# A change to a kernel

A Trainium2 kernel in Tile. Each change is traced through the code before it is run; then its result is given, and at the end why.

## The inputs

From the reference program:

~~~python
D_MODEL = 1024
BATCH = 1
SEQ = 512
DEPTH = 1
MEM_LEN = 256
HEAD_DIM = 64
NSA_HEADS = 8
NSA_KV_HEADS = 2
NSA_GROUP = NSA_HEADS // NSA_KV_HEADS
SB_HEADS = 8
MIX_WIDTH = (NSA_HEADS + SB_HEADS) * HEAD_DIM
CMP_LEN = 32
CMP_STRIDE = 16
CMP_HIDDEN = 256
SEL_BLOCK = 64
SEL_TOPK = 16
WINDOW = 512
Q_BLOCK = 128
ROT_DIM = HEAD_DIM // 4
ROPE_THETA = 500000.0
MEM_HEADS = 4
D_FF = 2816
NORM_EPS = 1e-6
NEG = -1e30
FORCE_SCORE = 1e4
KV_W = NSA_KV_HEADS * HEAD_DIM
IN_SPLITS = [NSA_HEADS * HEAD_DIM, KV_W, KV_W, KV_W, KV_W, KV_W, KV_W, NSA_HEADS * 3,
             SB_HEADS * HEAD_DIM, SB_HEADS * HEAD_DIM, SB_HEADS * HEAD_DIM]
IN_COLS = sum(IN_SPLITS)
kernel_name = "hymba_nsa_stickbreak_macaron_memory"
~~~

The reference program's inputs, by name, type and shape:

~~~text
x: float32 [1, 512, 1024]
mem: float32 [1, 256, 1024]
positions: int32 [1, 512]
ffn1_norm: float32 [1, 1024]
ffn1_wg: float32 [1, 1024, 2816]
ffn1_wu: float32 [1, 1024, 2816]
ffn1_wd: float32 [1, 2816, 1024]
mix_norm: float32 [1, 1024]
w_in: float32 [1, 1024, 2840]
nsa_q_norm: float32 [1, 64]
nsa_kc_norm: float32 [1, 64]
nsa_ks_norm: float32 [1, 64]
nsa_kw_norm: float32 [1, 64]
cmp_pos_k: float32 [1, 32, 64]
cmp_w1_k: float32 [1, 2048, 256]
cmp_w2_k: float32 [1, 256, 64]
cmp_pos_v: float32 [1, 32, 64]
cmp_w1_v: float32 [1, 2048, 256]
cmp_w2_v: float32 [1, 256, 64]
w_out: float32 [1, 1024, 1024]
mem_x_norm: float32 [1, 1024]
mem_kv_norm: float32 [1, 1024]
mem_wq: float32 [1, 1024, 256]
mem_wk: float32 [1, 1024, 256]
mem_wv: float32 [1, 1024, 256]
mem_q_norm: float32 [1, 64]
mem_k_norm: float32 [1, 64]
mem_wo: float32 [1, 256, 1024]
ffn2_norm: float32 [1, 1024]
ffn2_wg: float32 [1, 1024, 2816]
ffn2_wu: float32 [1, 1024, 2816]
ffn2_wd: float32 [1, 2816, 1024]
~~~

## The kernel

This version passes the check below. Parts that the changes do not touch are left out, as marked.

~~~python
import numpy as np
from contextlib import ExitStack
import concourse.bass as bass
import concourse.tile as tile
from concourse import mybir
F32 = mybir.dt.float32
F32R = mybir.dt.float32r
I32 = mybir.dt.int32
AF = mybir.ActivationFunctionType
OP = mybir.AluOpType
AX = mybir.AxisListType
P = 128
T = 512
D = 1024
ND = D // P
DFF = 2816
NF = DFF // P
MEM = 256
HD = 64
# ... lines 20 to 29 left out
BANKS = {"mm": 2, "at": 5, "sm": 1}
NRAW, NW = 4, 15
KEPT = {"wn": 0, "mq": 0, "mo": 0}
# ... lines 33 to 37 left out
C_ID, C_ONE, C_BD, C_ROT = (i * P for i in range(4))
C_CMA = 4 * P
C_CMK = C_CMA + NT * 32
C_FRQ = C_CMK + NT * 32
N_CONST = C_FRQ + 1
R_ID, R_TRI, R_NONE, R_SBM, R_NSM = (i * P for i in range(5))
G_F1, G_MIX, G_MX, G_MKV, G_F2, G_Q, G_KC, G_KS, G_KW, G_MQ, G_MK = 0, 8, 16, 24, 32, 40, 41, 42, 43, 44, 45
# ... lines 45 to 51 stand in the diff
UNITS = [("1g", NF), ("1u", NF), ("1d", ND * len(GROUPS)), ("vs", 4), ("sq", 4), ("sk", 4), ("ks", 1), ("kw", 1), ("vg", 4),
         ("kc", 1), ("vc", 1), ("qn", 4), ("ws", 4), ("mk", 2), ("mv", 2), ("wn", 4), ("mq", 2), ("mo", 2),
         ("2g", NF), ("2u", NF), ("2d", ND * len(GROUPS))]
UNIT_AT = {n: sum(k for _, k in UNITS[:i]) for i, (n, _) in enumerate(UNITS)}
MIDDLE = """sb_proj.1 sb_values nsa_values sb_proj.0 sb_head.0.1 rope sb_head.0.0 nsa_key.1 nsa_key.0 sb_head.1.0 sb_proj.2
sb_head.2.0 sb_head.2.1 sb_proj.3 sb_head.3.0 cmp_mlp.0 cmp_mlp.1 cmp_keys mem_norm sb_head.3.1 cmp_values nsa_query.1
nsa_query.2 nsa_query.3 nsa_query.0 nsa_scores.0.1 nsa_compressed.0 nsa_out.0.1 sb_head.1.1 wout_sb nsa_scores.1.0
nsa_compressed.1 nsa_scores.1.1 nsa_out.1.1 mem_keys nsa_scores.0.0 mem_values nsa_out.0.0 nsa_out.1.0 wout_nsa.0
mem_query.0.0 mem_head.0.0.1 mem_query.0.1 mem_head.0.0.0 nsa_compressed.2 mem_head.0.1.1 mem_head.0.1.0 mem_out.0
right.0.0 nsa_scores.2.1 right.0.1 nsa_scores.2.0 right.0.3 right.0.2 nsa_compressed.3 gate.12 nsa_out.2.1 gate.10
nsa_scores.3.0 nsa_scores.3.1 gate.14 nsa_out.2.0 nsa_out.3.1 nsa_out.3.0 gate.13 gate.1 wout_nsa.1 mem_query.1.1
mem_query.1.0 mem_head.1.0.1 gate.16 gate.11 mem_head.1.0.0 mem_head.1.1.1 mem_head.1.1.0 gate.20 mem_out.1 gate.9
right.1.2 gate.17 gate.19 right.1.0 right.1.1 gate.8 right.1.3 gate.15 gate.6 gate.21 gate.18"""
FREQS = np.float32(500000.0) ** (-np.arange(0, 16, 2, dtype=np.float32) / np.float32(16))
def _constants():
    c = np.zeros((P, N_CONST), np.float32)
    r = np.arange(P)
    c[:, C_ID:C_ID + P] = np.eye(P)
# ... lines 70 to 91 left out
    __slots__ = ("idx", "eng", "call", "calls", "ns", "deps", "users", "tiles", "new", "table", "port", "nbytes", "columns", "prio", "part", "missing",
                 "ready", "start", "end")
class Planner:
# ... lines 95 to 107 left out
    def __init__(self, tc):
# ... lines 109 to 111 left out
        self.ops = []
        self.slots = {}
# ... lines 114 to 118 left out
        self.first = {}
        self.bias = 0
        self.part = 0
        self.after = None
    def tile(self, t, tag, bufs, psum=False, keep=0):
        n = t.tensor.name
        self.slots[n] = tag
        self.limit[tag] = bufs
        self.keep[tag] = keep
        if psum:
            self.psum.add(n)
        return t
    def box(self, ap):
# ... lines 132 to 137 left out
        width = 1 + sum(abs(s) * (k - 1) for s, k in dims[1:])
        return n, p0, p0 + dims[0][1], c0, c0 + width
    def cost(self, eng, method, out, ins, args, kw):
        n = 1
        for s in out.shape[1:]:
            n *= s
# ... lines 144 to 151 stand in the diff
        if eng == "vector":
            if method == "reciprocal":
                return 65 + 6.3 * n
            if method == "tensor_reduce":
# ... lines 156 to 159 left out
            fast = method in ("tensor_copy", "tensor_scalar", "memset") and not src_psum
            return 65 + (0.52 if fast else 1.04) * n
        if eng == "gpsimd":
            return 60 + (2.3 if method == "tensor_tensor" else 1.16) * n
        return 50
    def shares(self, eng, method, ins):
        if eng == "gpsimd":
            return method != "memset"
# ... lines 168 to 170 left out
        return wide >= (1 if method in ("tensor_copy", "tensor_scalar") else 2)
    def on(self, kind, method, *args):
        calls = []
        for e in ENGINES[kind].split():
            a = args
            if method == "scale":
                out, src, factor = args
                a = (out, src, factor, 1.0, OP.mult, OP.mult)
            if method == "abs":
                out, src = args
                if e == "scalar":
# ... lines 182 to 187 stand in the diff
                calls.append((e, "activation", (out, src, AF.Copy), {}))
            else:
                calls.append((e, "activation", (out, src, AF.Copy), {"scale": factor}))
        self.add_any(calls)
    def add(self, eng, method, args, kw):
        self.add_any([(eng, method, args, kw)])
    def add_any(self, calls):
        op = Op()
        op.idx = len(self.ops)
        op.part = self.part
        op.prio = op.idx + self.bias
        op.calls = {}
        op.port = {}
        for eng, method, args, kw in calls:
            out = args[0]
            ins = [a for a in args[1:] if hasattr(a, "tensor")]
            ins += [a for k, a in kw.items() if k != "accum_out" and hasattr(a, "tensor")]
            op.calls[eng] = (method, args, kw, self.cost(eng, method, out, ins, args, kw))
            op.port[eng] = self.shares(eng, method, ins)
        eng, method, args, kw = calls[0]
        out = args[0]
        ins = [a for a in args[1:] if hasattr(a, "tensor")]
        ins += [a for k, a in kw.items() if k != "accum_out" and hasattr(a, "tensor")]
# ... lines 211 to 223 left out
        op.deps, op.users, op.tiles, op.new = set() if self.after is None else {self.after}, [], [], []
        for aps, write in ((ins, False), (outs, True)):
            for ap in aps:
                n, p0, p1, c0, c1 = self.box(ap)
                acc = self.access.setdefault(n, [])
                keep = []
                for a in acc:
                    i, w, q0, q1, d0, d1 = a
                    over = q0 < p1 and p0 < q1 and d0 < c1 and c0 < d1
                    if over and (write or w) and i != op.idx:
                        op.deps.add(i)
                    if not (write and p0 <= q0 and q1 <= p1 and c0 <= d0 and d1 <= c1):
                        keep.append(a)
                keep.append((op.idx, write, p0, p1, c0, c1))
                self.access[n] = keep
                if n in self.slots and n not in op.tiles:
                    op.tiles.append(n)
                    self.uses[n] = self.uses.get(n, 0) + 1
                    if n not in self.first:
                        self.first[n] = op.idx
                        op.new.append(n)
        self.ops.append(op)
    def order(self):
        for op in self.ops:
            for d in op.deps:
                self.ops[d].users.append(op.idx)
        hold = {}
        for _ in range(TRIES):
            out = self.attempt(hold)
            if out is not None:
                return out
        raise RuntimeError("the plan is stuck")
# ... lines 256 to 264 stand in the diff
        for op in ops:
            for n in op.new:
                waiting.setdefault(self.slots[n], []).append(op.idx)
        head = {t: 0 for t in waiting}
        started = [False] * len(ops)
        engines = ("tensor", "scalar", "vector", "gpsimd", "sync")
        heaps = {e: [] for e in engines}
        busy = {e: 0.0 for e in engines}
        events = []
        def push(op):
            for e in op.calls:
                heapq.heappush(heaps[e], (op.prio, op.idx))
        for op in ops:
            if op.missing == 0:
                push(op)
        table, dma_free, now, out = "e", 0.0, 0.0, []
        columns = {}
        port = {}
        def fits(op):
            if op.new and op.part in hold and not started[hold[op.part]]:
                return False
            need = {}
            for n in op.new:
                need[self.slots[n]] = need.get(self.slots[n], 0) + 1
            for t, k in need.items():
                w = waiting[t]
                while head[t] < len(w) and started[w[head[t]]]:
                    head[t] += 1
                if w[head[t]] != op.idx:
                    if t in BANKS and free["t2"] < ROOM:
                        return False
                    if self.keep[t] is not None:
                        k += self.keep[t]
                    else:
                        i = head[t]
                        while w[i] != op.idx and k <= free[t]:
                            k += not started[w[i]]
                            i += 1
                if free[t] < k:
                    return False
            return True
        while len(out) < len(ops):
            for e in engines:
                while busy[e] <= now:
                    skipped, got = [], None
                    while heaps[e]:
                        item = heapq.heappop(heaps[e])
                        if started[item[1]]:
                            continue
                        if fits(ops[item[1]]) and (not ops[item[1]].port[e] or port.get(e, 0) <= now):
                            got = ops[item[1]]
                            break
                        skipped.append(item)
                        if len(skipped) > SKIP:
                            break
                    for item in skipped:
                        heapq.heappush(heaps[e], item)
                    if got is None:
                        break
                    op = got
                    started[op.idx] = True
                    for n in op.new:
                        free[self.slots[n]] -= 1
                    op.eng = e
                    op.call = op.calls[e][:3]
                    ns = op.calls[e][3]
                    if op.table is not None and op.table != table:
                        table = op.table
                        ns += self.TABLE_NS
                    if e == "tensor":
                        tick = int(now / self.TICK_NS)
                        if columns.get(tick - 1, 0) < self.TICK_COLUMNS:
                            ns *= 2
                        columns[tick] = columns.get(tick, 0) + op.columns
# ... lines 339 to 345 left out
                    heapq.heappush(events, (op.end, 0, op.idx))
                    if op.end != busy[e]:
                        heapq.heappush(events, (busy[e], 2, op.idx))
                    out.append(op)
# ... lines 350 to 363 stand in the diff
                if kind == 0:
                    op = ops[i]
                    for n in op.tiles:
                        left[n] -= 1
                        if left[n] == 0:
                            heapq.heappush(events, (now + self.FREE_NS, 3, self.slots[n]))
                    for u in op.users:
                        v = ops[u]
# ... lines 372 to 382 left out
                elif kind == 1:
                    push(ops[i])
                elif kind == 3:
                    free[i] += 1
                if events and events[0][0] <= now:
                    _, kind, i = heapq.heappop(events)
# ... lines 389 to 400 left out
    def emit(self, op):
        method, args, kw = op.call
        return getattr(getattr(self.nc, op.eng), method)(*args, **kw)
class Kernel:
    def __init__(self, ctx, tc, xT, memT, pos, gains, const, conste, ws, wraw, pe, w2, out):
# ... lines 406 to 411 left out
        self.cp = ep(tc.tile_pool(name="const", bufs=1))
        self.wp = ep(tc.tile_pool(name="weights", bufs=3))
        self.sp = ep(tc.tile_pool(name="big", bufs=NBIG))
        self.mp = ep(tc.tile_pool(name="small", bufs=4))
# ... lines 416 to 421 left out
    def t2(self, dt=F32, shape=(P, T)):
        t = self.sp.tile(list(shape), dt, tag="t2", name=self.name("t"))
        return self.nc.tile(t, "t2", NBIG, keep=KEEP)
    def ps(self, tag="mm", shape=(P, T)):
        bufs = BANKS[tag]
        t = self.pp.tile(list(shape), F32, tag=tag, name=self.name("p"), bufs=bufs)
        return self.nc.tile(t, tag, bufs, psum=True)
    def small(self, shape, tag="s", bufs=4):
        t = self.mp.tile(list(shape), F32, tag=tag, name=self.name("s"), bufs=bufs)
        return self.nc.tile(t, tag, bufs)
    def wtile(self, tag, dt, bufs, shape=(P, T)):
        t = self.wp.tile(list(shape), dt, tag=tag, name=self.name(tag), bufs=bufs)
        return self.nc.tile(t, tag, bufs, keep=None)
# ... lines 435 to 437 left out
        raw = self.wtile("raw", F32, NRAW, (P, 1024))
# ... lines 439 to 442 left out
    def wsplit(self, src, tile=None):
        nc = self.nc
        w = src.shape[-1]
        hi, lo = [self.wtile("w", F32R, NW)[:, :w] if tile is None else tile(F32R)[:, :w] for _ in range(2)]
# ... lines 447 to 452 left out
        raw = self.load(name, i)
# ... lines 454 to 462 left out
        raw = self.wtile("raw", F32, NRAW, (P, 1024))
        self.nc.sync.dma_start(raw, self.wraw[i])
        return raw
    def mm3(self, out, w, x, first, last):
        nc = self.nc
        nc.tensor.matmul(out, w[0], x[0], start=first, stop=False, skip_group_check=True)
        nc.tensor.matmul(out, w[0], x[1], start=False, stop=False, skip_group_check=True)
        nc.tensor.matmul(out, w[1], x[0], start=False, stop=last, skip_group_check=True)
    def split(self, src, hi, lo, kind="copy"):
# ... lines 472 to 477 stand in the diff
        y, t = self.t2()[:pn, :w], self.t2()[:pn, :w]
        nc.scalar.activation(t, ps, AF.Ln, bias=self.eps[:pn], scale=1.0 / n)
        nc.scalar.activation(y, t, AF.Exp, scale=-0.5)
        nc.scalar.activation(t, y, AF.Square, scale=n ** -0.5)
        nc.vector.scalar_tensor_tensor(t, ps, n * EPS, t, OP.add, OP.mult)
        nc.vector.scalar_tensor_tensor(out, t, -3.0, y, OP.add, OP.mult)
    def setup(self):
# ... lines 485 to 488 left out
        self.one = self.cp.tile([P, 1], F32, name="one")
# ... lines 490 to 495 left out
        ps = self.ps("sm")[:, :P]
        for _ in range(NWARM):
            nc.tensor.matmul(ps, zero, zero, start=True, stop=True)
        nc.sync.dma_start(self.g, self.gains_d)
        self.x = [self.t2() for _ in range(ND)]
        raw = self.ahead["1g", 0] = self.wtile("raw", F32, NRAW, (P, 1024))
# ... lines 502 to 504 left out
        for d in range(1, ND):
            nc.sync.dma_start(self.x[d], self.xT[d])
            if d == 4:
                raw = self.ahead["1u", 0] = self.wtile("raw", F32, NRAW, (P, 1024))
# ... lines 509 to 515 stand in the diff
        nc.vector.tensor_scalar(self.gh[:, G_MQ - G_Q:G_MQ - G_Q + 1], self.g[:, G_MQ:G_MQ + 1], -0.5 * HD ** -0.5,
                                None, OP.mult)
        nc.vector.tensor_scalar(self.gm, self.g[:, :G_Q], -0.5, None, OP.mult)
        e = self.wtile("raw", F32, NRAW, (P, 1024))
        nc.sync.dma_start(e[:, :5 * P], self.conste_d)
        nc.scalar.activation(self.cr, e[:, :5 * P], AF.Copy)
    def norm_block(self, src, gcol, hi, lo, acc, first):
        nc = self.nc
        g = self.g[:, gcol:gcol + 1]
        nc.scalar.activation(hi, src, AF.Copy, scale=g)
        nc.vector.scalar_tensor_tensor(lo, src, g, hi.bitcast(F32), OP.mult, OP.subtract)
        self.square(src, acc, first)
    def square(self, src, acc, first):
        nc = self.nc
        if first:
            nc.scalar.activation(acc, src, AF.Square)
        else:
            sq = self.t2()[:, :src.shape[-1]]
            nc.scalar.activation(sq, src, AF.Square)
            nc.on("norm", "tensor_tensor", acc, acc, sq, OP.add)
    def norm_rstd(self, acc, out):
        w = acc.shape[-1]
        ps = self.ps("sm")[:, :w]
        self.nc.tensor.matmul(ps, self.c[:, C_ONE:C_ONE + P], acc, start=True, stop=True)
        self.rstd(ps, D, out)
    def norm_x(self, gcol):
        hs = []
        acc = self.t2()
# ... lines 544 to 550 left out
    def proj(self, ps, u, hs, first=True, last=True):
# ... lines 552 to 572 left out
        pu = self.ps("at")
# ... lines 574 to 609 left out
        for src, n0, n1 in ((t12, "t1", "t2"), (t34, "t3", "t4")):
# ... lines 611 to 614 left out
    def prod(self, ps, w, B, b, first=True):
# ... lines 616 to 621 left out
        raw = self.load(k + "g", f)
# ... lines 623 to 629 left out
    def wino_up(self, k, f, B, a, gt=None):
# ... lines 631 to 640 left out
        early = gt is not None
        X, Y, Z = self.ps("mm")[:, :H], self.ps("at"), self.ps("at")[:, :H]
        u2, u3 = [self.wtile("half", F32, NHALF, (P, H)) for _ in range(2)]
# ... lines 644 to 674 left out
        raw = self.load(k + "d", c * ND + j, n * P)
        u = [self.wsplit(raw[:, i * P:min(i + 4, n) * P]) for i in range(0, n, 4)]
        ps = self.ps("mm" if j % 2 else "at")
# ... lines 678 to 680 left out
        for part in FEED.split():
# ... lines 682 to 688 left out
    def pair(self):
        return self.t2(F32R), self.t2(F32R)
    def rope_tables(self):
# ... lines 692 to 721 left out
        nc.scalar.activation(k, a, AF.Sin, scale=0.5)
        nc.vector.tensor_tensor(k, k, k, OP.mult)
        nc.vector.tensor_scalar(self.C, k, -2.0, 1.0, OP.mult, OP.add)
    def head_norm(self, src, gcol, dst, rope=None):
        nc = self.nc
        w = src.shape[-1]
        sq = self.t2()[:, :w]
        nc.scalar.activation(sq, src, AF.Square)
        ps = self.ps("sm")[:, :w]
        nc.tensor.matmul(ps, self.c[:, C_BD:C_BD + P], sq, start=True, stop=True)
        r = self.t2()[:, :w]
        self.rstd(ps, HD, r)
        g = self.gh[:, gcol - G_Q:gcol - G_Q + 1]
        if rope is None:
            nc.vector.scalar_tensor_tensor(dst, src, g, r, OP.mult, OP.mult)
            return
        nc.vector.scalar_tensor_tensor(src, src, g, r, OP.mult, OP.mult)
        t = self.t2()[:, :w]
        nc.on("rope", "tensor_tensor", t, src, rope[1], OP.mult)
        pr = self.ps("sm")[:, :w]
        nc.tensor.matmul(pr, self.c[:, C_ROT:C_ROT + P], t, start=True, stop=True)
        nc.on("rope", "tensor_tensor", src, src, rope[0], OP.mult)
        nc.vector.tensor_tensor(dst, pr, src, OP.add)
    def rcol(self, r, n):
# ... lines 746 to 753 stand in the diff
    def v_evac(self, ps, col, dst):
        nc = self.nc
        src = ps.rearrange("p (h d) -> p h d", d=HD)
        nc.scalar.activation(dst[:, :, 0, :], src, AF.Copy, scale=col)
        nc.vector.scalar_tensor_tensor(dst[:, :, 1, :], src, col, dst[:, :, 0, :].bitcast(F32), OP.mult, OP.subtract)
    def sb_values(self, hs, col):
        V = []
        for t, ps in self.token_proj(hs, "vs", T, ["at"] * 4):
            v = []
            for i in range(2):
                v.append(self.t2(F32R).rearrange("p (h a d) -> p h a d", a=2, d=HD))
                self.v_evac(ps[:, i * 256:(i + 1) * 256], col[:, t:t + 1], v[i])
            V.append(v)
        return V
    def sb_proj(self, hs, r, b):
        nc = self.nc
        qk = []
        for which in range(2):
            u = self.unit(("sq", "sk")[which], b)
            ps = self.ps()
            self.proj(ps, u, hs)
            t = self.t2()
            if which == 0:
# ... lines 777 to 785 stand in the diff
        cr = self.cr
        banks = [self.ps("at") for _ in range(3)]
        place = [(0, 0), (1, 0), (2, 0), (1, 384)]
        used = [T, T, 256]
        def reg(kt, q0):
            b, c = place[kt]
# ... lines 792 to 798 stand in the diff
        sh, sl = [], []
        for b in range(3):
            w = used[b]
            t = self.t2()[:, :w]
            nc.on("abs", "abs", t, banks[b][:, :w])
            nc.scalar.activation(t, t, AF.Exp, scale=-1.0)
            nc.scalar.activation(t, t, AF.Ln, bias=1.0)
            nc.vector.scalar_tensor_tensor(t, banks[b][:, :w], 0.0, t, OP.max, OP.add)
            hi, lo = self.t2(F32R)[:, :w], self.t2(F32R)[:, :w]
            self.split(t, hi, lo, "pool copy")
            sh.append(hi)
            sl.append(lo)
        for kt in reversed(range(NT)):
            for k2 in reversed(range(kt, NT)):
                b, c = place[k2]
                w = cr[:, R_TRI:R_TRI + P] if k2 == kt else cr[:, R_NONE:R_NONE + P]
                for s in (sh, sl):
                    nc.tensor.matmul(reg(kt, k2), w, s[b][:, c:c + (NT - k2) * P], start=False,
                                     stop=(k2 == kt and s is sl), skip_group_check=True)
# ... lines 818 to 824 left out
        acc = self.ps("at")
        for kt in range(NT):
# ... lines 827 to 833 left out
    def cmp_mlp(self, ps, r, ui, pei):
        nc = self.nc
        A = self.wtile("raw", F32, NRAW, (P, 2, T))
        nc.sync.dma_start(A[:, :, T - 16:], self.pe_d[pei])
        for g in range(2):
            gp = slice(g * HD, (g + 1) * HD)
            nc.vector.scalar_tensor_tensor(A[:HD, g, :T - 16], ps[gp, :T - 16], -0.5, r[gp, :T - 16], OP.mult, OP.mult)
            nc.vector.scalar_tensor_tensor(A[HD:, g, :T - 16], ps[gp, 16:], -0.5, r[gp, 16:], OP.mult, OP.mult)
        po = [self.ps("at") for _ in range(2)]
# ... lines 843 to 849 left out
        hid = []
        for m in range(2):
# ... lines 852 to 863 left out
            nc.vector.tensor_scalar(t, t, 1.0, None, OP.add)
            nc.vector.reciprocal(t, t)
            nc.vector.tensor_tensor(h, h, t, OP.mult)
            hid.append(h)
        return hid
    def cmp_keys(self, hid):
        nc = self.nc
        nc.after = len(nc.ops) - 1
        ps = self.ps("sm")
        for m in range(2):
            nc.tensor.matmul(ps[:, :64], self.w2[:, m, :P], hid[m].rearrange("p g n -> p (g n)"),
# ... lines 875 to 881 left out
        for g in range(2):
            nc.vector.tensor_copy(rc[:, g * 32:g * 32 + 31], self.C[:, 31::16])
            nc.vector.tensor_copy(rs[:, g * 32:g * 32 + 31], self.S[:, 31::16])
# ... lines 885 to 903 stand in the diff
                nc.tensor.matmul(ps[:32, :HD], hid[m][:, g], self.w2[:, m, P:], start=(m == 0), stop=(m == 1))
            v = self.t2(F32R)
# ... lines 906 to 925 stand in the diff
        nc.scalar.activation(t[:, :256], t[:, :256], AF.Exp)
        nc.on("compressed", "tensor_tensor", tv, tv, mk[:, None, :].to_broadcast([P, 8, 32]), OP.mult)
        sm = self.small([P, 8], tag="sm")
        nc.vector.tensor_reduce(sm, tv, AX.X, OP.add)
        nc.vector.tensor_scalar(sm, sm, 1e-30, None, OP.max)
        nc.vector.reciprocal(sm, sm)
        gv = gates[:, qt].rearrange("p (g b r) -> p b g r", g=2, b=4)
# ... lines 933 to 950 stand in the diff
                nc.vector.tensor_reduce(nm, s[:, :w], AX.X, OP.max, negate=True)
                i = br * 4 + b
                at = i * w % (T // w * w)
                if at == 0:
                    t = self.t2()
                p = t[:, at:at + w]
                nc.scalar.activation(p, s[:, :w], AF.Exp, bias=nm, accum_out=sums[:, i:i + 1])
                ps_all.append(p)
# ... lines 959 to 963 left out
        for i in range(8):
            nc.on("softmax", "scale", ps_all[i], ps_all[i], sums[:, i:i + 1])
        return ps_all
    def nsa_out(self, qt, g, tv, ps_all, V, vc, o):
# ... lines 968 to 980 stand in the diff
                for b in range(4):
                    nc.tensor.transpose(pt[:, b * P:(b + 1) * P], ps_all[br * 4 + b][:, kt * P:(kt + 1) * P],
                                        self.c[:, C_ID:C_ID + P])
                hi, lo = self.t2(F32R), self.t2(F32R)
                self.evac_split(pt, hi, lo)
                v = V[kt][:, br * 2 + g].rearrange("p a d -> p (a d)")
                last = kt == qt and br == 1
                nc.tensor.matmul(acc, v, hi, start=False, stop=False, skip_group_check=True)
                nc.tensor.matmul(acc, v, lo, start=False, stop=last, skip_group_check=True)
        t2 = self.t2()
        nc.scalar.activation(t2[:HD], acc[HD:], AF.Copy)
        nc.vector.tensor_tensor(o[gp], acc[:HD].rearrange("p (b q) -> p b q", b=4),
                                t2[:HD].rearrange("p (b q) -> p b q", b=4), OP.add)
    def evac_split(self, ps, hi, lo):
        nc = self.nc
        nc.scalar.activation(hi, ps, AF.Copy)
        nc.vector.tensor_tensor(lo, ps, hi.bitcast(F32), OP.subtract)
    def mem_norm(self):
        nc = self.nc
        hi = [self.t2(F32R) for _ in range(4)]
        lo = [self.t2(F32R) for _ in range(4)]
        hs = [(hi[d // 2][:, d % 2 * MEM:(d % 2 + 1) * MEM], lo[d // 2][:, d % 2 * MEM:(d % 2 + 1) * MEM])
              for d in range(ND)]
        acc = self.t2()[:, :MEM]
        for d in range(ND):
            m = self.t2()[:, :MEM]
            nc.sync.dma_start(m, self.memT[d])
            self.norm_block(m, G_MKV + d, hs[d][0], hs[d][1], acc, d == 0)
        r = self.t2()[:, :MEM]
        self.norm_rstd(acc, r)
        return hs, r
    def mem_keys(self, hs, r):
        nc = self.nc
        k = []
        for b in range(2):
            u = self.unit("mk", b)
            ps = self.ps()[:, :MEM]
            self.proj(ps, u, hs)
            t = self.t2()[:, :MEM]
# ... lines 1020 to 1028 stand in the diff
        V = []
        for t, ps in self.token_proj(hs, "mv", MEM, ["mm"] * 2):
            v = self.t2(F32R).rearrange("p (h a d) -> p h a d", a=2, d=HD)
            self.v_evac(ps, col[:, t:t + 1], v)
            V.append(v)
        return V
    def mem_query(self, hs, r, b):
        nc = self.nc
        w = r.shape[-1]
        ps = self.ps()[:, :w]
        self.proj(ps, self.unit_of("mq", b), hs)
# ... lines 1040 to 1056 stand in the diff
        sm = self.small([P, 2], tag="msm")
        p = self.t2()
        for i in range(2):
            nc.scalar.activation(p[:, i * MEM:(i + 1) * MEM], sv[:, i], AF.Exp, bias=nm[:, i:i + 1],
                                 accum_out=sm[:, i:i + 1])
        nc.vector.reciprocal(sm, sm)
        for i in range(2):
            pi = p[:, i * MEM:(i + 1) * MEM]
            nc.on("softmax", "scale", pi, pi, sm[:, i:i + 1])
        pt = self.ps("at")
        for kt in range(2):
            for i in range(2):
                nc.tensor.transpose(pt[:, kt * HT + i * P:kt * HT + (i + 1) * P],
                                    p[:, i * MEM + kt * P:i * MEM + (kt + 1) * P], self.c[:, C_ID:C_ID + P])
        hi, lo = self.t2(F32R), self.t2(F32R)
        self.evac_split(pt, hi, lo)
        a = self.ps("at")[:, :HT]
        for kt in range(2):
            v = V[kt].rearrange("p a d -> p (a d)")
            nc.tensor.matmul(a, v, hi[:, kt * HT:(kt + 1) * HT], start=(kt == 0), stop=False)
            nc.tensor.matmul(a, v, lo[:, kt * HT:(kt + 1) * HT], start=False, stop=(kt == 1))
        t2 = self.t2()[:, :HT]
        nc.scalar.activation(t2[:HD], a[HD:], AF.Copy)
        nc.vector.tensor_tensor(ot[hp], a[:HD], t2[:HD], OP.add)
    def mem_out(self, o, half, acc):
        nc = self.nc
        HT = T // 2
        hc = slice(half * HT, (half + 1) * HT)
        for j in range(ND):
            ps = self.ps("mm" if j % 2 else "at")[:, :HT]
            for b in range(2):
# ... lines 1088 to 1091 left out
                s = slice(n % 4 * P, (n % 4 + 1) * P)
                self.mm3(ps, (h[:, s], l[:, s]), o[b], b == 0, b == 1)
            nc.vector.tensor_tensor(self.x[j][:, hc], ps, self.x[j][:, hc], OP.add)
            self.square(self.x[j][:, hc], acc[:, hc], j == 0)
    def nsa_key(self, hs, r, name, gcol):
        ps = self.ps()
        self.proj(ps, self.unit(name), hs)
# ... lines 1099 to 1116 stand in the diff
        gates = self.cp.tile([P, NT, 24], F32, name="gates")
        for t, ps in self.token_proj(hs, "vg", 280, ["mm", "mm", "at", "at"]):
            v = self.t2(F32R).rearrange("p (h a d) -> p h a d", a=2, d=HD)
            self.v_evac(ps[:, :256], col[:, t:t + 1], v)
            VN.append(v)
# ... lines 1122 to 1124 left out
        nc.vector.tensor_scalar(gates, gates, 1.0, None, OP.add)
        nc.vector.reciprocal(gates, gates)
        return VN, gates
    def wout_sb(self, osb):
        u = None
        for j in range(ND):
# ... lines 1131 to 1134 left out
            self.nc.vector.tensor_tensor(self.x[j], ps, self.x[j], OP.add)
    def wout_nsa(self, oh, half):
        HT = T // 2
        hc = slice(half * HT, (half + 1) * HT)
        osn = [tuple(a[:, b % 2] for a in oh[half][b // 2]) for b in range(4)]
        nhs = []
        acc = self.t2()[:, :HT]
        u = None
        for j in range(ND):
# ... lines 1144 to 1148 left out
            self.nc.vector.tensor_tensor(x, ps, x, OP.add)
            t = self.t2(F32R).rearrange("p (a q) -> p a q", a=2)
            self.norm_block(x, G_MX + j, t[:, 0], t[:, 1], acc, j == 0)
            nhs.append((t[:, 0], t[:, 1]))
        r = self.t2()[:, :HT]
        self.norm_rstd(acc, r)
        return nhs, r
    def middle(self, hs, r):
        nc = self.nc
        HT = T // 2
# ... lines 1159 to 1161 left out
        oh = [[tuple(self.t2(F32R).rearrange("p (b q) -> p b q", b=2) for _ in range(2)) for _ in range(2)]
              for _ in range(2)]
        facc, fr = self.t2(), self.t2()
        B, early = {}, {}
        def rope():
            self.rope_tables()
        def sb_values():
            d["vs"] = self.sb_values(hs, col)
        def sb_proj(b):
# ... lines 1171 to 1177 stand in the diff
                self.split(d["o", b], *osb[b])
        def nsa_key(i):
            kk[i] = self.nsa_key(hs, r, ("ks", "kw")[i], (G_KS, G_KW)[i])
        def nsa_values():
            d["vn"], d["gates"] = self.nsa_values(hs, col)
        def cmp_mlp(i):
# ... lines 1184 to 1187 left out
            self.proj(ps, self.unit(("kc", "vc")[i]), hs)
            d["hid", i] = self.cmp_mlp(ps, r, 4 * i, i)
        def cmp_keys():
            d["kc"] = self.cmp_keys(d["hid", 0])
        def cmp_values():
            d["vc"] = self.cmp_values(d["hid", 1])
        def nsa_query(b):
            q[b] = self.nsa_query(hs, r, b)
        def nsa_compressed(qt):
            d["tv", qt] = self.nsa_compressed(qt, [q[b] for b in range(4)], d["kc"], d["gates"])
# ... lines 1198 to 1200 left out
        def nsa_out(qt, g):
            self.nsa_out(qt, g, d["tv", qt], d["s", qt, g], d["vn"], d["vc"], d["no", qt])
            d["nd", qt] = d.get(("nd", qt), 0) + 1
            if d["nd", qt] == 2:
                qh = slice((qt % 2) * P, (qt % 2 + 1) * P)
                for i in range(2):
                    hi, lo = oh[qt // 2][i]
                    self.split(d["no", qt][:, 2 * i:2 * i + 2], hi[:, :, qh], lo[:, :, qh])
# ... lines 1209 to 1213 left out
        def mem_keys():
            d["mk"] = self.mem_keys(*d["mn"])
        def mem_values():
            d["mv"] = self.mem_values(*d["mn"])
        def wout_nsa(half):
            assert d["ws"] and d["nd", 2 * half] == d["nd", 2 * half + 1] == 2
            d["mh", half] = self.wout_nsa(oh, half)
        def mem_query(half, b):
# ... lines 1222 to 1228 stand in the diff
                self.split(d["mt", half, b], *o)
        def mem_out(half):
            self.mem_out([d["mo", half, b] for b in range(2)], half, facc)
            hc = slice(half * HT, (half + 1) * HT)
            self.norm_rstd(facc[:, hc], fr[:, hc])
            d["mr", half] = True
        def right(half, i):
            assert d["mr", half]
            self.right(B, G_F2, fr, half, i)
        def gate(f):
            early[f] = self.wino_gate("2", f, B)
        for part in MIDDLE.split():
            name, *index = part.split(".")
            nc.part += 1
            locals()[name](*[int(i) for i in index])
        nc.part += 1
        return B, early
    def run(self):
# ... lines 1247 to 1249 left out
        As = [self.pair() for _ in range(NF)]
        B, early, n, m = {}, {}, 0, 0
        for part in FIRST.split():
# ... lines 1253 to 1261 left out
        hs, acc = [self.pair() for _ in range(ND)], self.t2()
# ... lines 1263 to 1269 left out
        B, early = self.middle(hs, r)
# ... lines 1271 to 1282 left out
def _stream(f):
    w_in = f["w_in"][0]
    qn, kc, vc, ks, vs, kw, vw, gt, qs, kS, vS = np.split(w_in, np.cumsum([512] + [128] * 6 + [24, 512, 512]), axis=1)
# ... lines 1286 to 1321 left out
    raw = []
# ... lines 1323 to 1334 left out
def kernel(**inputs):
# ... lines 1336 to 1338 left out
    arrays, args = {}, []
    for name, a in _arrays(inputs).items():
        arrays[f"in_{name}_dram"] = a
        args.append(nc.dram_tensor(f"in_{name}_dram", a.shape, mybir.dt.from_np(a.dtype), kind="ExternalInput").ap())
    args.append(nc.dram_tensor("out_0_dram", (ND, P, T), F32, kind="ExternalOutput").ap())
# ... lines 1344 to 1348 left out
~~~

## The check

Each version is built for the chip and then run in the instruction-level simulator with its race detector on. The run must end, and the outputs must be finite and agree with the reference within bounds. A version can fail by a data race, a semaphore race, a deadlock, NaN or inf, wrong values, a read of memory that it has not written, or a refusal by the build. The simulator fills memory that was never written with NaN and refuses most reads of bytes that still belong to an earlier tile. Tile gives a tile its slot at its first write; tiles of one tag take their slots in the order in which the code first writes them, while other ready work may be reordered; a deadlock over slots is found when the kernel is built. The race detector takes semaphore waits and drains, with what follows from them, as order. Queue order serves between TensorE's matmuls and transposes, except in the row-tile case below; on another engine it does not order a compute instruction's write after an earlier compute instruction's read, whatever the distance. It also counts as data races, when nothing orders them, two engines on one PSUM bank and 32-partition quadrant, reads included; two matmuls from different row tiles of one tiling mode into one bank and quadrant; and two Pool instructions in which different Q7 cores both read or both write the same 16 partitions, the cores being counted from each operand's start partition. A wait on an engine's compute instruction covers its earlier compute instructions. Most reads of SBUF or PSUM bytes last written under another tensor's name are refused, padding included.

## Change 1, to the kernel above

~~~diff
--- before.py
+++ after.py
@@ -45,7 +45,8 @@
 N_GAIN = 46
 ENGINES = {"weight": "scalar", "weight low": "vector", "weight sum": "vector", "right": "vector gpsimd",
            "right copy": "scalar", "copy": "scalar", "low": "vector", "pool copy": "scalar", "norm": "vector gpsimd",
-           "rope": "gpsimd", "compressed": "vector", "softmax": "gpsimd", "abs": "vector scalar"}
+           "rope": "gpsimd", "compressed": "vector", "softmax": "gpsimd", "abs": "vector scalar",
+           "double": "vector scalar gpsimd"}
 GROUPS = 8, 8, 6
 FEED = """1 0 4 7 2 3 5 6 8 0.1 0.0 9 11 0.3 0.4 13 12 0.2 10 0.5 16 14 0.6 15 0.7 17 1.0 1.5 18 1.6 20 1.1 1.4 19 1.3
 1.2 21 2.2 2.0 2.1 2.5 1.7 2.3 2.7 2.4 2.6"""
@@ -144,8 +145,8 @@
         src_psum = any(a.tensor.name in self.psum for a in ins)
         if eng == "tensor":
             if method == "transpose" or ins[0].dtype == F32R:
-                return max(109, n / 2.4 + 3)
-            return max(214, n / 0.6 + 5)
+                return max(109, n / 2.4 + 13)
+            return max(214, n / 0.6 + 90)
         if eng == "scalar":
             extra = 93 * sum(hasattr(kw.get(k), "tensor") for k in ("bias", "scale"))
             return 95 + 0.833 * n + extra + (60 if kw.get("accum_out") is not None else 0)
@@ -182,6 +183,8 @@
                     calls.append((e, "activation", (out, src, AF.Abs), {}))
                 else:
                     calls.append((e, "tensor_scalar", (out.bitcast(I32), src.bitcast(I32), 2 ** 31 - 1, None, OP.bitwise_and), {}))
+            elif method == "tensor_copy" and e == "scalar":
+                calls.append((e, "activation", (*args, AF.Copy), {}))
             elif e != "scalar":
                 calls.append((e, "tensor_scalar" if method == "scale" else method, a, {}))
             elif factor == 1.0:
@@ -256,9 +259,11 @@
     def attempt(self, hold):
         import heapq
         ops = self.ops
+        last = {}
         for op in ops:
             op.missing = len(op.deps)
             op.ready = 0.0
+            last[op.part] = op.idx
         free = dict(self.limit)
         left = dict(self.uses)
         waiting = {}
@@ -350,14 +355,17 @@
             if len(out) == len(ops):
                 break
             if not events:
-                late = min(i for h in heaps.values() for i in h if not started[i[1]] and ops[i[1]].part not in hold)
-                tags = {self.slots[n] for n in ops[late[1]].new}
-                early = [op for op in out if op.part > ops[late[1]].part and op.part not in hold
-                         and any(self.slots[n] in tags and left[n] for n in op.new)]
-                if not early:
+                blocked = [ops[i] for _, i in sorted({i for h in heaps.values() for i in h}) if not started[i]]
+                blocked.append(next(ops[i] for i in waiting["t2"] if not started[i]))
+                for late in blocked:
+                    tags = {self.slots[n] for n in late.new}
+                    early = [op.part for op in out if op.part > late.part and hold.get(op.part, 0) < last[late.part]
+                             and any(self.slots[n] in tags and left[n] for n in op.new)]
+                    if early:
+                        hold[max(early)] = last[late.part]
+                        break
+                else:
                     raise RuntimeError("the plan is stuck")
-                part = max(op.part for op in early)
-                hold[part] = max(op.idx for op in ops if op.part == ops[late[1]].part)
                 return None
             now, kind, i = heapq.heappop(events)
             while True:
@@ -472,6 +480,24 @@
         nc = self.nc
         nc.on(kind, "scale", hi, src, 1.0)
         nc.on("low", "tensor_tensor", lo, src, hi.bitcast(F32), OP.subtract)
+    def stack(self, src, j, out):
+        nc = self.nc
+        a, b = slice(j * HD, (j + 1) * HD), slice((1 - j) * HD, (2 - j) * HD)
+        nc.on("copy", "scale", out[a], src[a], 1.0)
+        nc.on("low", "tensor_tensor", out[b], src[a], out[a].bitcast(F32), OP.subtract)
+        return out
+    def double(self, src, j, hi, lo):
+        nc = self.nc
+        a, b = slice(j * HD, (j + 1) * HD), slice((1 - j) * HD, (2 - j) * HD)
+        nc.on("copy", "scale", hi[a], src[a], 1.0)
+        nc.on("low", "tensor_tensor", lo[a], src[a], hi[a].bitcast(F32), OP.subtract)
+        for t in (hi, lo):
+            nc.on("double", "tensor_copy", t[b], t[a].bitcast(F32))
+        return hi, lo
+    def mm2(self, out, x, k, first, last):
+        nc = self.nc
+        nc.tensor.matmul(out, x, k[0], start=first, stop=False, skip_group_check=True)
+        nc.tensor.matmul(out, x, k[1], start=False, stop=last, skip_group_check=True)
     def rstd(self, ps, n, out):
         nc = self.nc
         pn, w = ps.shape
@@ -509,7 +535,7 @@
                 nc.sync.dma_start(raw, self.ws[UNIT_AT["1u"]])
         nc.sync.dma_start(self.c, self.const_d)
         nc.bias = 0
-        nc.vector.memset(self.one, -0.5)
+        nc.vector.tensor_scalar(self.one, self.c[:, C_ID:C_ID + 1], -0.5, None, OP.mult)
         nc.vector.memset(self.eps, EPS)
         nc.vector.tensor_scalar(self.gh, self.g[:, G_Q:], -0.5, None, OP.mult)
         nc.vector.tensor_scalar(self.gh[:, G_Q - G_Q:1], self.g[:, G_Q:G_Q + 1], -0.5 * HD ** -0.5, None, OP.mult)
@@ -746,8 +772,8 @@
         nc = self.nc
         ps = self.ps("sm")
         for t in range(n):
-            nc.tensor.matmul(ps[:, t:t + 1], r[0:1, t * P:(t + 1) * P], self.one[0:1, 0:1],
-                             start=(t == 0), stop=(t == n - 1), skip_group_check=True)
+            nc.tensor.matmul(ps[:, t:t + 1], r[:, t * P:(t + 1) * P], self.one, start=(t == 0), stop=(t == n - 1),
+                             skip_group_check=True)
         out = self.small([P, NT], tag="rcol", bufs=2)
         nc.vector.tensor_copy(out[:, :n], ps[:, :n])
         return out
@@ -777,9 +803,10 @@
                 nc.vector.scalar_tensor_tensor(t, ps, -0.5 * HD ** -0.5, r, OP.mult, OP.mult)
             else:
                 nc.vector.scalar_tensor_tensor(t, ps, -0.5, r, OP.mult, OP.mult)
-            hi, lo = self.pair()
-            self.split(t, hi, lo)
-            qk.append((hi, lo))
+            if which == 0:
+                qk.append([self.stack(t, j, self.t2(F32R)) for j in range(2)])
+            else:
+                qk.append([self.double(t, j, *self.pair()) for j in range(2)])
         return qk
     def sb_head(self, q, k, V, h, hp, o):
         nc = self.nc
@@ -792,7 +819,9 @@
             return banks[b][:, c + (q0 - kt) * P:c + (NT - kt) * P]
         for kt in range(NT):
             ks = slice(kt * P, (kt + 1) * P)
-            self.mm3(reg(kt, kt), (k[0][hp, ks], k[1][hp, ks]), (q[0][hp, kt * P:], q[1][hp, kt * P:]), kt < 3, False)
+            for i in range(2):
+                nc.tensor.matmul(reg(kt, kt), k[i][:, ks], q[:, kt * P:], start=kt < 3 and i == 0, stop=False,
+                                 skip_group_check=True)
             b, c = place[kt]
             nc.tensor.matmul(banks[b][:, c:c + P], cr[:, R_ID:R_ID + P], cr[:, R_SBM:R_SBM + P],
                              start=False, stop=False, skip_group_check=True)
@@ -885,19 +914,15 @@
         nc.after = None
         kf = self.t2()
         self.head_norm(t[:, :64], G_KC, kf[:, :64], rope=(rc, rs))
-        kb = self.t2()
+        k = self.t2(F32R)[:, :P].rearrange("p (g a n) -> p g a n", g=2, a=2)
+        self.split(kf[:, :64].rearrange("p (g n) -> p g n", g=2), k[:, :, 0], k[:, :, 1])
+        return k
+    def cmp_values(self, hid):
+        nc = self.nc
+        out = self.t2(F32R).rearrange("p (k n) -> p k n", k=4)
         nc.after = len(nc.ops) - 1
-        nc.vector.memset(kb[:, :64], 0.0)
+        nc.vector.memset(out.bitcast(F32), 0.0)
         nc.after = None
-        for g in range(2):
-            gp = slice(g * HD, (g + 1) * HD)
-            nc.vector.tensor_copy(kb[gp, g * 32:(g + 1) * 32], kf[gp, g * 32:(g + 1) * 32])
-        hi, lo = self.t2(F32R), self.t2(F32R)
-        self.split(kb[:, :64], hi[:, :64], lo[:, :64])
-        return hi[:, :64], lo[:, :64]
-    def cmp_values(self, hid):
-        nc = self.nc
-        out = []
         for g in range(2):
             ps = self.ps("sm")
             for m in range(2):
@@ -906,20 +931,24 @@
             t = self.t2()
             nc.vector.tensor_copy(t[:32, :HD], ps[:32, :HD])
             self.split(t[:32, :HD], v[:32, :HD], v[:32, HD:P])
-            out.append(v[:32, :P])
+            for a in range(2):
+                k = 2 * a + g
+                nc.on("double", "tensor_copy", out[32 * k:32 * k + 32, k], v[:32, :P].bitcast(F32))
         return out
     def nsa_compressed(self, qt, q, kc, gates):
         nc = self.nc
         qs = slice(qt * P, (qt + 1) * P)
         pc = self.ps("at")
-        for b in range(4):
-            self.mm3(pc[:, b * 64:(b + 1) * 64], (q[b][0][:, qs], q[b][1][:, qs]), kc, b == 0, b == 3)
-        pcv = pc[:, :256].rearrange("p (h n) -> p h n", n=32)
+        for h in range(8):
+            nc.tensor.matmul(pc[:, h * 64:(h + 1) * 64], q[h // 2][h % 2][:, qs], kc[:, h % 2].rearrange("p a n -> p (a n)"),
+                             start=(h == 0), stop=(h == 7), skip_group_check=True)
+        pcv = pc.rearrange("p (h a n) -> p h a n", a=2, n=32)
         ma = self.c[:, C_CMA + qt * 32:C_CMA + qt * 32 + 32]
         mk = self.c[:, C_CMK + qt * 32:C_CMK + qt * 32 + 32]
         t = self.t2()
         tv = t[:, :256].rearrange("p (h n) -> p h n", n=32)
-        nc.vector.tensor_tensor(tv, pcv, ma[:, None, :].to_broadcast([P, 8, 32]), OP.add)
+        nc.vector.tensor_tensor(tv, pcv[:, :, 0], ma[:, None, :].to_broadcast([P, 8, 32]), OP.add)
+        nc.vector.tensor_tensor(tv, pcv[:, :, 1], tv, OP.add)
         mx = self.small([P, 8], tag="mx")
         nc.vector.tensor_reduce(mx, tv, AX.X, OP.max)
         nc.vector.tensor_tensor(tv, tv, mx[:, :, None].to_broadcast([P, 8, 32]), OP.subtract)
@@ -933,18 +962,22 @@
         nc.vector.tensor_tensor(sm.rearrange("p (b g) -> p b g", g=2), sm.rearrange("p (b g) -> p b g", g=2),
                                 gv[:, :, :, 0], OP.mult)
         nc.on("compressed", "tensor_tensor", tv, tv, sm[:, :, None].to_broadcast([P, 8, 32]), OP.mult)
-        return tv
+        pt = self.ps("at")[:, :256]
+        for i in range(2):
+            nc.tensor.transpose(pt[:, i * P:(i + 1) * P], t[:, i * P:(i + 1) * P], self.c[:, C_ID:C_ID + P])
+        out = self.t2(F32R).rearrange("p (a n) -> p a n", a=2)
+        self.evac_split(pt, out[:, 0], out[:, 1])
+        return out
     def nsa_scores(self, qt, g, q, k, gates):
         nc = self.nc
         w = (qt + 1) * P
         qs = slice(qt * P, (qt + 1) * P)
-        gp = slice(g * HD, (g + 1) * HD)
         sums = self.small([P, 8], tag="sums")
         ps_all = []
         for br in range(2):
             for b in range(4):
                 s = self.ps("at")
-                self.mm3(s[:, :w], (q[b][0][gp, qs], q[b][1][gp, qs]), (k[br][0][gp, :w], k[br][1][gp, :w]), True, False)
+                self.mm2(s[:, :w], q[b][g][:, qs], [a[:, :w] for a in k[br][g]], True, False)
                 nc.tensor.matmul(s[:, qt * P:w], self.cr[:, R_ID:R_ID + P], self.cr[:, R_NSM:R_NSM + P],
                                  start=False, stop=True, skip_group_check=True)
                 nm = self.small([P, 1], tag="nm", bufs=8)
@@ -968,13 +1001,11 @@
         nc = self.nc
         gp = slice(g * HD, (g + 1) * HD)
         acc = self.ps("at")
-        pt = self.ps("at")
-        for b in range(4):
-            nc.tensor.transpose(pt[:32, b * P:(b + 1) * P], tv[:, b * 2 + g], self.c[:, C_ID:C_ID + P])
-        hi, lo = self.t2(F32R), self.t2(F32R)
-        self.evac_split(pt[:32], hi[:32], lo[:32])
-        nc.tensor.matmul(acc, vc[g], hi[:32], start=True, stop=False, skip_group_check=True)
-        nc.tensor.matmul(acc, vc[g], lo[:32], start=False, stop=False, skip_group_check=True)
+        av = acc.rearrange("p (i a q) -> p i a q", i=2, a=2)
+        for a in range(2):
+            for part in range(2):
+                nc.tensor.matmul(av[:, :, a], vc[:, 2 * a + g], tv[:, part].rearrange("p (i q) -> p i q", i=2),
+                                 start=(a == 0 and part == 0), stop=False, skip_group_check=True)
         for kt in range(qt + 1):
             for br in range(2):
                 pt = self.ps("at")
@@ -1020,9 +1051,9 @@
             nc.vector.scalar_tensor_tensor(t, ps, -0.5, r, OP.mult, OP.mult)
             d = self.t2()[:, :MEM]
             self.head_norm(t, G_MK, d)
-            kh, kl = self.t2(F32R)[:, :MEM], self.t2(F32R)[:, :MEM]
-            self.split(d, kh, kl)
-            k.append((kh, kl))
+            for j in range(2):
+                t = self.t2(F32R)
+                k.append(self.double(d, j, t[:, :MEM], t[:, MEM:]))
         return k
     def mem_values(self, hs, r):
         col = self.rcol(r, 2)
@@ -1040,17 +1071,15 @@
         t, d = self.t2()[:, :w], self.t2()[:, :w]
         nc.vector.scalar_tensor_tensor(t, ps, -0.5, r, OP.mult, OP.mult)
         self.head_norm(t, G_MQ, d)
-        hi, lo = self.t2(F32R)[:, :w], self.t2(F32R)[:, :w]
-        self.split(d, hi, lo)
-        return hi, lo
+        q = self.t2(F32R).rearrange("p (j q) -> p j q", j=2)
+        return [self.stack(d, j, q[:, j]) for j in range(2)]
     def mem_head(self, q, k, V, j, ot):
         nc = self.nc
         HT = T // 2
         hp = slice(j * HD, (j + 1) * HD)
         s = self.ps("at")
         for i in range(2):
-            qs = slice(i * P, (i + 1) * P)
-            self.mm3(s[:, i * MEM:(i + 1) * MEM], (q[0][hp, qs], q[1][hp, qs]), (k[0][hp], k[1][hp]), i == 0, i == 1)
+            self.mm2(s[:, i * MEM:(i + 1) * MEM], q[:, i * P:(i + 1) * P], k, i == 0, i == 1)
         sv = s.rearrange("p (i n) -> p i n", i=2)
         nm = self.small([P, 2], tag="mnm")
         nc.vector.tensor_reduce(nm, sv, AX.X, OP.max, negate=True)
@@ -1099,18 +1128,14 @@
         t, d = self.t2(), self.t2()
         self.nc.vector.scalar_tensor_tensor(t, ps, -0.5, r, OP.mult, OP.mult)
         self.head_norm(t, gcol, d, rope=(self.C, self.S))
-        hi, lo = self.pair()
-        self.split(d, hi, lo)
-        return hi, lo
+        return [self.double(d, g, *self.pair()) for g in range(2)]
     def nsa_query(self, hs, r, b):
         ps = self.ps()
         self.proj(ps, self.unit("qn", b), hs)
         t, d = self.t2(), self.t2()
         self.nc.vector.scalar_tensor_tensor(t, ps, -0.5, r, OP.mult, OP.mult)
         self.head_norm(t, G_Q, d, rope=(self.C, self.S))
-        hi, lo = self.pair()
-        self.split(d, hi, lo)
-        return hi, lo
+        return [self.stack(d, g, self.t2(F32R)) for g in range(2)]
     def nsa_values(self, hs, col):
         nc = self.nc
         VN = []
@@ -1171,7 +1196,8 @@
             d["p", b] = self.sb_proj(hs, r, b)
             d["o", b] = self.t2()
         def sb_head(b, j):
-            self.sb_head(*d["p", b], d["vs"], 2 * b + j, slice(j * HD, (j + 1) * HD), d["o", b])
+            q, k = d["p", b]
+            self.sb_head(q[j], k[j], d["vs"], 2 * b + j, slice(j * HD, (j + 1) * HD), d["o", b])
             d["done", b] = d.get(("done", b), 0) + 1
             if d["done", b] == 2:
                 osb[b] = self.pair()
@@ -1222,7 +1248,7 @@
             d["mq", half, b] = self.mem_query(*d["mh", half], b)
             d["mt", half, b] = self.t2()[:, :HT]
         def mem_head(half, b, j):
-            self.mem_head(d["mq", half, b], d["mk"][b], [v[:, b * 2 + j] for v in d["mv"]], j, d["mt", half, b])
+            self.mem_head(d["mq", half, b][j], d["mk"][b * 2 + j], [v[:, b * 2 + j] for v in d["mv"]], j, d["mt", half, b])
             d["md", half, b] = d.get(("md", half, b), 0) + 1
             if d["md", half, b] == 2:
                 d["mo", half, b] = o = tuple(self.t2(F32R)[:, :HT] for _ in range(2))
~~~

### Trace

1. Hunks in order.
 - `ENGINES` gains `"double": "vector scalar gpsimd"`.
 - Planner tensor costs rise. `on` learns `tensor_copy` for scalar. `attempt` changes how it picks a part to hold.
 - New helpers `stack`, `double` and `mm2` write 64-partition halves.
 - `self.one` becomes -0.5 times identity column 0. `rcol` contracts over 128 rows.
 - `sb_proj`/`sb_head`, `nsa_key`, `nsa_query`, `mem_keys`, `mem_query`, `mem_head` and `nsa_scores` move to stacked operands, tag `t2`.
 - `cmp_keys`, `cmp_values`, `nsa_compressed` and `nsa_out` get new layouts.

2. Does the new `on` branch work? For scalar, `(*args, AF.Copy)` gives `activation(out, src, Copy)`. For vector and gpsimd the call stays `tensor_copy(out, src)`. The undefined `factor` is never reached, because the scalar case is caught above it. Closed.

3. Planner. `last[part]` ends at the part's highest op index. `hold[max(early)] = last[late.part]` is raised only when it is below that value, so repeated attempts change something. The live set grows: each `sb_proj` holds 2 + 4 tiles instead of 4, and each `nsa_key` 4 instead of 2. `NBIG` and `TRIES` are left out, so the total cannot be formed. An emitted plan has allocated slots against `free`, which follows releases. No printed line shows a stuck plan.

4. `self.one`: `self.c` is loaded by `dma_start(self.c, self.const_d)` just above. Column `C_ID` of the identity is 1 at partition 0 and 0 elsewhere, so `one` is -0.5 at partition 0 and zero elsewhere. `rcol` then sums `r[p, q] * one[p]` to -0.5·r[0, q]. `r` comes from `norm_rstd`, whose all-ones matmul writes all 128 rows, so no NaN multiplies a zero. Value unchanged.

5. `stack` and `mm2` values, j = 0: `out[0:64]` is q-hi and `out[64:128]` is `src[a] - out[a]`, which is q-lo. `double` gives `hi` as k-hi in both halves and `lo` as k-lo in both. `mm2` sums (qh+ql)·kh + (qh+ql)·kl, which is right. j = 1 mirrors it. Both SBUF inputs of the vector subtract start at the same partition, so the quadrant hang clause of the Trainium skill's VectorE page does not apply.

6. `sb_head` flags: kt = 0, 1, 2 start banks 0, 1, 2. kt = 3 goes to bank 1, column 384, with start false, after kt = 1 cleared that bank's bits, so it overwrites. `mem_head`: i = 0 starts, i = 1 overwrites columns 256 to 511. Right.

7. `nsa_compressed`: eight heads times 64 columns fill 512. h = 0 starts, and the others find clear bits. `kc[:, h % 2]` is hi then lo, 32 each, and the two vector adds join them with the mask. This needs `kf` to hold the same key in both 64-row halves. `w2[:, m, :P]` is 128 wide against 64 for the values, and the old code took each group from its own half, which fits duplicated weights. The packing itself is left out.

8. `nsa_out`: a transpose of chunk i puts head h = 4i + 2a + g at partitions 32(2a+g). `vc[:, 2a+g]` is nonzero only there, after a memset over the whole tile. b = 2i + a matches `"p (i a q)"`. For a = 0, part 0 starts; a = 1 overwrites its own columns. Each v is [32, 128], copied to `out[32*k:32*k+32, k]` with starts 0, 32, 64 and 96. Values hold.

9. F32R memset through `out.bitcast(F32)`: zeros are exact under any rounding. Whether the builder objects to such a writer is not shown, and the Trainium skill does not say.

10. Now the Pool form of `double`. Printed Pool users before the change are "rope", "softmax", "norm" and "right"; the first three act on whole 128-partition operands starting at 0. The new call `nc.on("double", "tensor_copy", t[b], t[a].bitcast(F32))` with j = 0 reads partitions 0–63 and writes 64–127. With j = 1 it reads 64–127 and writes 0–63. Counted from each operand's start, cores 0–3 do that work. A full-width Pool op has cores 4–7 on partitions 64–127.
 So for j = 0, core 0 writes 64–79 where a full-width op has core 4 write them; for j = 1 the reads clash the same way. The check counts this as a data race when unordered, and it names partitions, reads included, so separate tiles do not excuse it. The Trainium skill's GPSIMD page says consecutive Pool instructions are no barrier between Q7 cores.

11. Can Pool get such a copy? There are 16 in `sb_proj`, 8 in `nsa_key`, 8 in `mem_keys`, and 4 in `cmp_values`. Each sits in three heaps. Whenever scalar and vector are busy and the port is free, the gpsimd loop takes it, for about 654 ns at 512 columns. Those two engines carry evacuations, exponentials and splits all through `MIDDLE`, so Pool very likely takes several.

12. Is the neighbour ordered by something else? Take `nsa_key.1 nsa_key.0`. The doubles of key 1 feed only score matmuls much later. Key 0's "rope" multiply is Pool only and waits on a vector write of `src`, which does not depend on key 1's doubles. Tile adds waits from tile accesses, and the two share no bytes, so no wait from a tile access joins them. Separate bytes are found too for `mem_keys` placed between `nsa_scores.1.1` and `nsa_scores.0.0`, whose "softmax" scales are Pool only and 128 wide, and for `sb_proj.2` and `sb_proj.3` beside rope work.
 A softmax scale of a score that uses the doubled key is ordered through TensorE and ScalarE, but that covers only dependent pairs.

13. Do doubles clash with each other? j = 0 and j = 1 use cores 0–3 on every half, both for reads and writes, so no. The `cmp_values` copies use cores 0–1 at starts 32, 64 and 96. A write at 32–63 clashes with a j = 1 double, where cores 2–3 write it. This adds cases.

14. Weighing: arithmetic, flags and layouts trace clean. Slot pressure and the bitcast memset stay open but show no failing line. The offset Pool copies beside full-width Pool multiplies, with no shared tile, are the fault met first. What remains uncertain is which copies the planner gives to Pool. The forecast is a data race between Pool instructions.

Verdict before the run: it fails with a data race (chance of passing: 32 in 100).

### Result

The version deadlocked.

~~~text
DeadlockException: Deadlock detected!
Tile raw1560_1637 (needed by I-7971, InstDMACopy from kernel.py::411) is waiting for a slot of tag 'raw' of pool 'weights' (bufs=4); all of that tag's slots are held by raw1433_1510, raw1502_1579, raw1517_1594, raw1555_1632.
Tile s1745_1822 (needed by I-7922, InstActivation from kernel.py::411) is waiting for a slot of tag 'sums' of pool 'small' (bufs=4); all of that tag's slots are held by s1352_1429, s1439_1516, s1467_1544, s1532_1609.
If the tiles on a line above must be live at the same time, raise bufs= for their tag or give some of them another tag.
  line 1370, in kernel: with tile.TileContext(nc) as tc:
~~~

## Trying a fix

The first line concerns `raw`; the second says that I-7922, an activation, needs a fifth `sums` tile, s1745_1822, while four fill `bufs=4`. In `nsa_scores` eight Exp activations write disjoint columns `sums[:, i:i+1]`, so none depends on another. Only the first in code order carries the tile in `op.new`. When `fits` refuses it for want of a `sums` slot, a later one does not list `sums` in `op.new` and can be emitted. Tile then places s1745 there, before the last use of every holder; the `raw` wait likely follows. The doubled operands and new costs moved the plan onto this old gap. A repair must make every user wait until the tile's first writer has started. `fits` covers all tags, including `q` in `mem_query` and `A` in `cmp_mlp`. Separately, step 10's offset Pool copies need removing.

~~~diff
--- before.py
+++ after.py
@@ -47,5 +47,5 @@
            "right copy": "scalar", "copy": "scalar", "low": "vector", "pool copy": "scalar", "norm": "vector gpsimd",
            "rope": "gpsimd", "compressed": "vector", "softmax": "gpsimd", "abs": "vector scalar",
-           "double": "vector scalar gpsimd"}
+           "double": "vector scalar"}
 GROUPS = 8, 8, 6
 FEED = """1 0 4 7 2 3 5 6 8 0.1 0.0 9 11 0.3 0.4 13 12 0.2 10 0.5 16 14 0.6 15 0.7 17 1.0 1.5 18 1.6 20 1.1 1.4 19 1.3
@@ -289,4 +289,6 @@
             if op.new and op.part in hold and not started[hold[op.part]]:
                 return False
+            if any(n not in op.new and not started[self.first[n]] for n in op.tiles):
+                return False
             need = {}
             for n in op.new:
~~~

No operation can now be emitted before the one that reserves its tile's slot, so Tile's first writes match the planner's count. First writers have lower indices, so the new condition makes no cycle. Refused operations remain in the heaps and count toward `SKIP`, which may alter the plan or leave it stuck; `TRIES` is not printed. Taking Pool from `double` removes step 10's offset Pool copies. Untested values and the tighter `t2` supply remain the main risks. Chance of passing: 66 in 100.

The patched version was refused by the build.

~~~text
RuntimeError: the plan is stuck
  line 1301, in run: nc.issue()
  line 405, in issue: for op in self.order():
  line 255, in order: out = self.attempt(hold)
  line 370, in attempt: raise RuntimeError("the plan is stuck")
~~~

### A second try, on top of the first

The Tile deadlock did not reappear, but no plan was built, so it is not shown cured. The first patch fell short: it likely ordered too strictly. `attempt` raised because no blocked operation had a later part to hold. In `nsa_scores` the four `br == 1` scores can take four of the five `at` banks once `nsa_key.1` is done, before `s` number 0 has one. Their Exp activations were then forced to wait for activation 0 of the same part, even with a `sums` slot free, and the handler seeks only `part > late.part`. That this exact case arose is likely, not printed. A repair has to charge the slot to whichever operation is emitted first on the tile, as Tile does. So `waiting`, `fits`, the decrement of `free` and the choice of a part to hold must all go by untaken tiles, not `op.new`.

~~~diff
--- before.py
+++ after.py
@@ -270,7 +270,8 @@
         for op in ops:
             for n in op.new:
-                waiting.setdefault(self.slots[n], []).append(op.idx)
+                waiting.setdefault(self.slots[n], []).append(n)
         head = {t: 0 for t in waiting}
         started = [False] * len(ops)
+        taken = {}
         engines = ("tensor", "scalar", "vector", "gpsimd", "sync")
         heaps = {e: [] for e in engines}
@@ -287,16 +288,15 @@
         port = {}
         def fits(op):
-            if op.new and op.part in hold and not started[hold[op.part]]:
-                return False
-            if any(n not in op.new and not started[self.first[n]] for n in op.tiles):
+            new = [n for n in op.tiles if n not in taken]
+            if new and op.part in hold and not started[hold[op.part]]:
                 return False
             need = {}
-            for n in op.new:
+            for n in new:
                 need[self.slots[n]] = need.get(self.slots[n], 0) + 1
             for t, k in need.items():
                 w = waiting[t]
-                while head[t] < len(w) and started[w[head[t]]]:
+                while head[t] < len(w) and w[head[t]] in taken:
                     head[t] += 1
-                if w[head[t]] != op.idx:
+                if w[head[t]] not in new:
                     if t in BANKS and free["t2"] < ROOM:
                         return False
@@ -305,6 +305,6 @@
                     else:
                         i = head[t]
-                        while w[i] != op.idx and k <= free[t]:
-                            k += not started[w[i]]
+                        while w[i] not in new and k <= free[t]:
+                            k += w[i] not in taken
                             i += 1
                 if free[t] < k:
@@ -331,6 +331,8 @@
                     op = got
                     started[op.idx] = True
-                    for n in op.new:
-                        free[self.slots[n]] -= 1
+                    for n in op.tiles:
+                        if n not in taken:
+                            taken[n] = op.part
+                            free[self.slots[n]] -= 1
                     op.eng = e
                     op.call = op.calls[e][:3]
@@ -359,9 +361,9 @@
             if not events:
                 blocked = [ops[i] for _, i in sorted({i for h in heaps.values() for i in h}) if not started[i]]
-                blocked.append(next(ops[i] for i in waiting["t2"] if not started[i]))
+                blocked += [ops[self.first[n]] for n in waiting["t2"] if n not in taken][:1]
                 for late in blocked:
-                    tags = {self.slots[n] for n in late.new}
-                    early = [op.part for op in out if op.part > late.part and hold.get(op.part, 0) < last[late.part]
-                             and any(self.slots[n] in tags and left[n] for n in op.new)]
+                    tags = {self.slots[n] for n in late.tiles if n not in taken}
+                    early = [part for n, part in taken.items() if part > late.part
+                             and hold.get(part, 0) < last[late.part] and self.slots[n] in tags and left[n]]
                     if early:
                         hold[max(early)] = last[late.part]
~~~

Each slot is now counted at the first emitted access, which is where Tile gives it, so a later activation may go first only when a `sums` slot is free. Same-part scores can drain again. The handler sees every live tile by the part that took it. The risk is another stuck plan, since emissions without a slot are no longer possible and `TRIES` is unknown; values of the new layouts also remain unrun. Chance of passing: 60 in 100.

The patched version passed the check.

The run bears out the slot accounting: the plan is built and the check passes, though not on a chip. The patch makes the planner charge a slot where Tile gives it. The emitted order is not printed, and taking Pool out of `double` also changes the plan. That `accum_out` is recorded as an output rests on left-out lines. First try: "make every user wait until the tile's first writer has started" is false, since a later writer may open the tile. "so the new condition makes no cycle" holds for the order of indices alone: waits for slots can still close a cycle with it. The stuck plan's `at` story guesses at an unprinted schedule. "step 10's offset Pool copies need removing" is unproven, and it gives up the change's Pool option.

## Why change 1 failed

Tile gives a slot at the first write in emitted order, a given rule of the builder. The planner must therefore charge whichever operation opens the tile. `self.first[n] = op.idx` goes by code order instead, and writes to disjoint columns have no dependency to make the two orders agree.

The faulty accounting stands in the kernel before the change. Only the schedule that it produced kept it from the check; the new costs, operations and holds gave another order.

On a chip. The build stops while the instructions are being ordered, so no program exists and nothing reaches a chip.

The trace in hindsight. Step 3 went wrong: "An emitted plan has allocated slots against `free`, which follows releases." It looked at holds and the growth of `t2`, and never asked whether the op charged is the op that opens the tile. The overlap test `over = q0 < p1 and p0 < q1 and d0 < c1 and c0 < d1`, beside the column writes to `sums`, shows that it need not be. The exact schedule could not be computed, but the hole was visible. Step 1 errs in a detail: `mm2` writes no 64-partition halves, but issues two matmuls into `out`. Step 14 repeats the mistake of step 3: it says that slot pressure shows "no failing line" and calls the Pool copies "the fault met first", though the build stops before any race check.

Steps 10 to 12 forecast a Pool race. The core map and the counts of 16, 8, 8 and 4 copies are right. Step 12, however, took the absence of shared bytes as absence of order, though waits on later instructions cover earlier ones, and no printed line shows which copies Pool would receive. The patched version takes Pool out of `double`, so its pass neither confirms nor refutes that race.

To carry over. When a change alters costs or ops under a planner that counts slots, check that the slot is charged to whichever op writes the tile first in the emitted order. Tiles filled by independent writes to disjoint columns or partitions are the case to test.
